# A change to a kernel

A Trainium2 kernel in Tile for eight cores. Each change is traced through the code before it is run; then its result is given, and at the end why.

## The inputs

From the reference program:

~~~python
D_MODEL = 1024
BATCH = 1
SEQ = 512
DEPTH = 1
D_PLE = 256
M_HEADS = 4
M_QK = 128
M_V = 256
M_WIDTH = M_HEADS * M_V
M_CHUNK = 64
CONV_W = 4
A_HEADS = 8
A_DH = 64
A_WIDTH = A_HEADS * A_DH
IDX_HEADS = 8
IDX_DH = 64
TOPK_MAX = 256
Q_BLOCK = 128
REL_BUCKETS = 32
REL_MAX_DIST = 128
D_MIX = M_WIDTH + A_WIDTH
EPS = 1e-6
PROJ_SIZES = [
    M_HEADS * M_QK,
    M_HEADS * M_QK,
    M_WIDTH,
    M_WIDTH,
    M_WIDTH,
    2 * M_HEADS,
    A_WIDTH,
    A_WIDTH,
    A_WIDTH,
    A_WIDTH,
    IDX_HEADS * IDX_DH,
    IDX_DH,
    IDX_HEADS,
]
PROJ_TOTAL = int(sum(PROJ_SIZES))
SPLIT_POINTS = [int(v) for v in np.cumsum(PROJ_SIZES)[:-1]]
kernel_name = "hybrid_mlstm_dsa_parallel_heads"
_drawn_inputs = setup_float32
def setup_float32(seed: int = 0) -> dict:
    key = jax.random.key(0)
    ks = jax.random.split(key, 16)
    f32 = jnp.float32
    x = jax.random.normal(ks[0], (BATCH, SEQ, D_MODEL), f32)
    p = jax.random.normal(ks[1], (DEPTH, BATCH, SEQ, D_PLE), f32)
    w_in = jax.random.normal(ks[2], (DEPTH, D_MODEL, PROJ_TOTAL), f32) * D_MODEL ** -0.5
    i_bias = 0.1 * jax.random.normal(ks[3], (DEPTH, M_HEADS), f32)
    f_bias = jnp.linspace(3.0, 6.0, M_HEADS, dtype=f32)[None] + 0.1 * jax.random.normal(ks[4], (DEPTH, M_HEADS), f32)
    b_gate = jnp.concatenate([i_bias, f_bias], axis=-1)
    conv_w = jax.random.normal(ks[5], (DEPTH, CONV_W, 2 * M_HEADS * M_QK), f32) * CONV_W ** -0.5
    w_out = jax.random.normal(ks[6], (DEPTH, D_MIX, D_MODEL), f32) * D_MIX ** -0.5
    norm_in = 1.0 + 0.1 * jax.random.normal(ks[7], (DEPTH, D_MODEL), f32)
    m_norm = 1.0 + 0.1 * jax.random.normal(ks[8], (DEPTH, M_WIDTH), f32)
    rel_bias = 0.5 * jax.random.normal(ks[9], (REL_BUCKETS, A_HEADS), f32)
    w_ple = jax.random.normal(ks[10], (DEPTH, D_PLE, D_MODEL), f32) * D_PLE ** -0.5
    w_ple_gate = jax.random.normal(ks[11], (DEPTH, D_MODEL, D_MODEL), f32) * D_MODEL ** -0.5
    norm_final = 1.0 + 0.1 * jax.random.normal(ks[12], (D_MODEL,), f32)
    return {"x": x, "p": p, "w_in": w_in, "b_gate": b_gate, "conv_w": conv_w, "w_out": w_out,
            "norm_in": norm_in, "m_norm": m_norm, "rel_bias": rel_bias, "w_ple": w_ple,
            "w_ple_gate": w_ple_gate, "norm_final": norm_final}
def setup_float32(seed=0):
    import zlib
    import numpy as np
    out = dict(_drawn_inputs(seed))
    spreads = {}
    factors = {}
    for name, (base, spread) in spreads.items():
        noise = np.random.default_rng([zlib.crc32(name.encode()), seed]).standard_normal(out[name].shape)
        drawn = base * np.exp(spread * noise) if base else spread * noise
        out[name] = __import__('jax').numpy.asarray(drawn.astype(out[name].dtype))
    for name, factor in factors.items():
        out[name] = (out[name] * factor).astype(out[name].dtype)
    return out
def setup_inputs():
    return {k: jnp.asarray(v).astype(jnp.bfloat16) for k, v in setup_float32(0).items()}
~~~

## The kernel

This version passes the check below. Lines that stand in the diff are not repeated here, as marked.

~~~python
import math
import numpy as np
from concourse import mybir
import concourse.bass as bass
from concourse.libnrt import PhysicalAddress, logical_to_physical_core_id
from concourse.replica_groups import get_cc_xor_peer_info
f32 = mybir.dt.float32
bf = mybir.dt.bfloat16
ALU = mybir.AluOpType
AF = mybir.ActivationFunctionType
AX = mybir.AxisListType
ET = mybir.EngineType
CORES = ("core_a", "core_b", "hbm")
EPS = 1e-6
BIG = 1e30
GRP = [list(range(8))]
def input_shard_spec():
    return {"p": (None, None, CORES, None), "x": (None, CORES, None), "m_norm": (None, CORES)}
def _bf16(a):
    import ml_dtypes
    return np.ascontiguousarray(a.astype(ml_dtypes.bfloat16))
def _constants():
    p = np.arange(128)
    ident = np.eye(128)
    sel = np.zeros((128, 2, 128))
    for j in range(2):
        for m in range(128):
            sel[64 * j + m % 64, j, m] = 1.0
    delta = (p[:, None] % 64 == np.arange(64)[None, :]).astype(np.float64)
    flip = (p[:, None] // 64 == p[None, :] // 64) & (p[:, None] % 64 == 63 - p[None, :] % 64)
    rowsel = np.zeros((128, 8, 128))
    for e in range(8):
        for part in range(3):
            rowsel[part * 8 + e, e, :] = 1.0
    cb = np.concatenate([ident, sel.reshape(128, 256), delta, flip.astype(np.float64)], axis=1)
    tri = (p[:, None] <= p[None, :]).astype(np.float64)
    swap = (p[:, None] == (p[None, :] + 64) % 128).astype(np.float64)
    pair = (p[:, None] % 64 == p[None, :] % 64).astype(np.float64)
    cf = np.concatenate([tri, swap], axis=1).astype(np.float32)
    dist = np.maximum(511 - np.arange(1024), 0)
    lg = np.log(np.maximum(dist, 1).astype(np.float32) / np.float32(16))
    large = 16 + (lg / np.float32(math.log(8.0)) * np.float32(16)).astype(np.int32)
    bucket = np.where(dist < 16, dist, np.minimum(large, 31))
    onehot = (np.arange(32)[:, None] == bucket[None, :]).astype(np.float64)
    half = p // 64
    t = p % 64
    mask = np.zeros((8, 128, 256))
    for c in range(8):
        s = half[:, None] * 256 + np.arange(256)[None, :]
        mask[c] = np.where(s <= (c * 64 + t)[:, None], 0.0, -BIG)
    return _bf16(cb), cf, pair.astype(np.float32), _bf16(onehot), _bf16(mask), _bf16(rowsel[0:24].reshape(24, 1024))
def kernel(tc, ins, outs):
    nc = tc.nc
    V, S, G, T = nc.vector, nc.scalar, nc.gpsimd, nc.tensor
    cb_np, cf_np, pair_np, oh_np, mask_np, rs_np = _constants()
    cb_d = nc.inline_tensor(cb_np, name="k_cb")
    cf_d = nc.inline_tensor(cf_np, name="k_cf")
    pair_d = nc.inline_tensor(pair_np, name="k_pair")
    oh_d = nc.inline_tensor(oh_np, name="k_oh")
    mask_d = nc.inline_tensor(mask_np, name="k_mask")
    rs_d = nc.inline_tensor(rs_np, name="k_rs")
    win = ins["w_in"][0]
    x_d = ins["x"][0]
    with tc.sbuf_pool(name="sb", bufs=1) as sb, \
            tc.sbuf_pool(name="wk", bufs=2) as wk, \
            tc.psum_pool(name="ps", bufs=4) as ps, \
            tc.tile_pool(name="dr", bufs=1, space=bass.MemoryType.DRAM) as drp:
        def mm_tile(shape, dt=f32, name="mm"):
            return ps.tile(shape, dt, name=name, tag="mm", bufs=4)
        def lg_tile(shape, dt=f32, name="lg"):
            return ps.tile(shape, dt, name=name, tag="lg", bufs=4)
        def st(shape, name, dt=bf):
            return sb.tile(shape, dt, name=name)
        def dma(out, in_):
            return nc.sync.dma_start(out=out, in_=in_)
        def wload(tile_ap, off, n):
            return dma(tile_ap, win[:, bass.ds(off, n)].rearrange("(k p) n -> p k n", p=128))
        ikr = st([128, 8, 64], "ikr")
        uT = st([128, 8, 512], "uT")
        uTv = uT[:].rearrange("p k (r t) -> p k r t", r=8)
        qr = st([128, 8, 64], "qr")
        kr = st([128, 9, 512], "kr")
        vr = st([128, 8, 4, 64], "vr")
        azr = st([128, 8, 64], "azr")
        hr = st([128, 8, 2, 64], "hr")
        qkx = st([128, 2, 512], "qkx")
        V.memset(qr[:], 0.0)
        evs = [st([128, 8, 256], "ev%d" % f) for f in range(2)]
        def after(inst, dep):
            tc.add_manual_dep(inst.ins, dep.ins.name, mybir.DependencyInfo(mybir.DependencyClass.Sync, mybir.DependencyReason.DATA), reason="queue order")
        with tc.manual_schedule(engines={ET.PE, ET.Activation, ET.DVE, ET.Pool, ET.SP}), \
# ... lines 92 to 97 stand in the diff
            pair = st([128, 128], "pair", f32)
            dma(pair[:], pair_d[:, :])
            sm8 = st([8, 128], "sm8")
            dma(sm8[:], ins["norm_in"][0].rearrange("(k p) -> k p", p=128))
            cb = st([128, 576], "cb")
            dma(cb[:], cb_d[:, :])
            ident = cb[:, 0:128]
            sel = cb[:, 128:384].rearrange("p (j m) -> p j m", j=2)
            delta = cb[:, 384:448]
            flip = cb[:, 448:576]
            wik = st([128, 8, 72], "wik")
            dma(wik[:], win[:, 6664:6736].rearrange("(k p) n -> p k n", p=128))
            wiq = st([128, 8, 512], "wiq")
            for q in range(2):
                dma(wiq[:, 4 * q:4 * q + 4, :], win[512 * q:512 * q + 512, 6152:6664].rearrange("(k p) n -> p k n", p=128))
            pid = nc.sync.partition_id()
            head = pid // 2
            gpid = nc.gpsimd.partition_id()
            ghead = gpid // 2
            oh = st([32, 576], "oh")
            dma(oh[:], oh_d[:, bass.ds(448 - pid * 64, 576)])
            rb = st([32, 8], "rb")
            dma(rb[:], ins["rel_bias"][:, :])
            maskc = st([128, 256], "maskc")
            dma(maskc[:], mask_d[bass.ds(pid, 1), :, :].rearrange("a p f -> (a p) f"))
# ... lines 123 to 129 stand in the diff
            iqbd = st([128, 4, 2, 64], "iqbd")
            G.memset(iqbd[:], 0.0)
            ones_b = st([128, 128], "ones_b")
            G.memset(ones_b[:], 1.0)
            pad = st([128, 515], "pad")
            G.memset(pad[:, 0:3], 0.0)
            qkscale = st([128, 1], "qkscale", f32)
            G.memset(qkscale[0:64], 0.125)
            G.memset(qkscale[64:128], 1.0)
            c1e18 = st([128, 1], "c1e18", f32)
            G.memset(c1e18[:], 1e-18)
            ones_f = st([128, 128], "ones_f", f32)
            zer = st([128, 512], "zer", f32)
            ssq = st([128, 1], "ssq", f32)
            rstd = st([128, 1], "rstd", f32)
            junk = st([128, 512], "junk")
            S.activation(out=junk[:], in_=x2[:], func=AF.Square, accum_out=ssq[:])
            ssp = mm_tile([128, 1], name="ssp")
            T.matmul(ssp[:], lhsT=pair[:], rhs=ssq[:], start=True, stop=True)
            gp = mm_tile([128, 8], bf, name="gp")
            T.transpose(gp[:], sm8[:, :], cb[0:8, 0:8])
            gcol = st([128, 8], "gcol", f32)
            V.tensor_scalar(out=rstd[:], in0=ssp[:], scalar1=1.0 / 1024, scalar2=EPS, op0=ALU.mult, op1=ALU.add)
            G.tensor_tensor(out=rstd[:], in0=rstd[:], in1=mhalf[:], op=ALU.pow)
            V.tensor_copy(gcol[:], gp[:])
            uo = st([128, 512], "uo")
            V.tensor_scalar(out=uo[:], in0=x2[:], scalar1=rstd[:], scalar2=None, op0=ALU.mult)
            tp = mm_tile([128, 4, 2, 64], bf, name="tp")
            for c in range(4):
                T.transpose(tp[:, c, :, :].rearrange("p a b -> p (a b)"), uo[:, 128 * c:128 * c + 128], ident)
            uTo = st([128, 8, 64], "uTo")
            V.tensor_tensor(out=uTo[:].rearrange("p (d c) t -> p d c t", d=2), in0=tp[:].rearrange("p c d t -> p d c t"),
                            in1=gcol[:].rearrange("p (d c) -> p d c", d=2).unsqueeze(3).broadcast_to([128, 2, 4, 64]), op=ALU.mult)
            ikp = mm_tile([128, 64], name="ikp")
            for k in range(8):
                for d in range(2):
                    T.matmul(ikp[64 * d:64 * d + 64, :], lhsT=wik[:, k, 0:64], rhs=uTo[:, k, :], start=k == 0, stop=k == 7)
            iko = st([128, 64], "iko")
# ... lines 168 to 174 stand in the diff
            for j in range(4):
                for k in range(8):
                    T.matmul(iqp[:, j, :], lhsT=wiq[:, k, 128 * j:128 * j + 128], rhs=uTo[:, k, :], start=k == 0, stop=k == 7)
            iwp = mm_tile([128, 4], name="iwp")
            for k in range(8):
                for d in range(2):
                    T.matmul(iwp[64 * d:64 * d + 64, :], lhsT=uTo[:, k, :], rhs=wik[:, k, 64 + d::2], start=k == 0, stop=k == 7)
            S.activation(out=iqbd[0:64, :, 0, :], in_=iqp[0:64], func=AF.Copy)
            V.tensor_copy(iqbd[64:128, :, 1, :], iqp[64:128])
            iws = st([128, 4], "iws", f32)
            V.tensor_scalar(out=iws[:], in0=iwp[:], scalar1=float(64 ** -0.5 * 8 ** -0.5), scalar2=None, op0=ALU.mult)
            wsel = st([128, 4, 64], "wsel")
            V.tensor_tensor(out=wsel[:], in0=delta.unsqueeze(1).broadcast_to([128, 4, 64]), in1=iws[:].unsqueeze(2).broadcast_to([128, 4, 64]), op=ALU.mult)
            bsb = st([8, 576], "bsb")
            for d in range(2):
# ... lines 190 to 207 stand in the diff
            rsl = st([24, 8, 128], "rsl")
# ... lines 209 to 236 stand in the diff
                T.matmul(qk[:], lhsT=iqbd[:, j, :, :], rhs=ikr[:], start=True, stop=True)
                if j % 2 == 0:
                    S.activation(out=rel[:, j, :], in_=qk[:], func=AF.Relu)
                else:
                    V.tensor_scalar(out=rel[:, j, :], in0=qk[:], scalar1=0.0, scalar2=None, op0=ALU.max)
            scp = mm_tile([128, 256], name="scp")
            for j in range(4):
                for hf in range(2):
                    T.matmul(scp[64 * hf:64 * hf + 64, :], lhsT=wsel[:, j, :], rhs=rel[:, j, 256 * hf:256 * hf + 256], start=j == 0, stop=j == 3)
            sc0 = st([128, 256], "sc0", f32)
            V.tensor_tensor(out=sc0[:], in0=scp[:], in1=maskc[:], op=ALU.add)
            L = st([128, 128], "L", f32)
            scw = st([128, 256], "scw", f32)
            def topk(r0, r1):
                for r in range(r0, r1):
                    src = sc0 if r == 0 else scw
                    V.max(out=L[:, 8 * r:8 * r + 8], in_=src[:])
                    if r < 15:
                        V.match_replace(out=scw[:], in_to_replace=L[:, 8 * r:8 * r + 8], in_values=src[:], imm_value=-3e38)
            def proj(w, name, m=128):
                pt = mm_tile([m, 512], name=name)
                for k in range(8):
                    T.matmul(pt[:], lhsT=w[:, k, :], rhs=uT[:, k, :], start=k == 0, stop=k == 7)
# ... lines 260 to 265 stand in the diff
            qs = qkT[0:64, :].rearrange("p (s f) -> p s f", s=8)
            for arm in tc.SwitchCoreId([ET.Pool], n=128):
                par = arm.logical & 1
# ... lines 269 to 329 stand in the diff
            res = st([128, 2, 8], "res", f32)
            G.tensor_copy(parts[:, 0, :], abv)
            G.tensor_tensor(out=res[:, 0, :], in0=abv, in1=parts[:, 0, :], op=ALU.subtract)
# ... lines 333 to 376 stand in the diff
                lg = lg_tile([128, 512], name="lg")
                T.matmul(lg[:], lhsT=qr[:, 2 * j:2 * j + 2, :], rhs=kr[:, 2 * j + 1, :], start=True, stop=False, skip_group_check=True)
                T.matmul(lg[:], lhsT=flip, rhs=bias[:, j, :], start=False, stop=True, skip_group_check=True)
                lgs.append(lg)
            PT = st([128, 4, 512], "PT")
            sts = []
            def stmm(i):
                w = 512 - 128 * i
                stt = mm_tile([128, 512], name="st")
                T.matmul(stt[:, 0:w], lhsT=km[:, 128 * i:128 * i + 128], rhs=qm[:, 128 * i:512], start=True, stop=True)
                sts.append(stt)
# ... lines 388 to 401 stand in the diff
            V.tensor_copy(mrg[:, 128:129], lsw[:, 127:128])
            thr = st([128, 1], "thr", f32)
            V.tensor_reduce(out=thr[:], in_=mrg[:], axis=AX.X, op=ALU.max)
# ... lines 405 to 422 stand in the diff
            feat = st([128, 12, 64], "feat")
            Ps = []
            hold = {}
            def soft(j):
                lgm = wk.tile([128, 512], f32, name="lgm", bufs=3)
                nmx = wk.tile([128, 1], f32, name="nmx", bufs=4)
                V.tensor_tensor_reduce(out=lgm[:], in0=lgs[j][:], in1=mkf[:], scale=-1.0, scalar=3e38, op0=ALU.add, op1=ALU.min, accum_out=nmx[:])
                P = wk.tile([128, 512], bf, name="P", bufs=4)
                sm = wk.tile([128, 1], f32, name="sm", bufs=4)
                S.activation(out=P[:], in_=lgm[:], func=AF.Exp, scale=-1.0, bias=nmx[:], accum_out=sm[:])
                Ps.append((P, sm))
            def scale(j):
                P, sm = Ps[j]
                V.reciprocal(out=sm[:], in_=sm[:])
                V.tensor_scalar(out=P[:], in0=P[:], scalar1=sm[:], scalar2=None, op0=ALU.mult)
            def transp(j):
                P, sm = Ps[j]
                pt_ = mm_tile([128, 4, 128], bf, name="ptp2")
                for c in range(4):
# ... lines 442 to 448 stand in the diff
                    V.tensor_copy(pts[:], hold[j][:])
                hold[j] = pts
            def av(j):
                for d in range(2):
                    h = 2 * j + d
# ... lines 454 to 496 stand in the diff
            evac(3, V)
            av(2)
            pT = st([128, 2, 64], "pT")
            ptp = mm_tile([128, 2, 64], bf, name="ptp")
            for k in range(2):
                T.transpose(ptp[:, k, :], po[:, 128 * k:128 * k + 128], cb[0:64, 0:64])
            S.activation(out=pT[:], in_=ptp[:], func=AF.Copy)
            av(3)
            hN = lg_tile([128, 512], name="hN")
            T.matmul(hN[:], lhsT=ident, rhs=x2[:], start=True, stop=False, skip_group_check=True)
# ... lines 507 to 512 stand in the diff
                    T.matmul(ssm[:, h, :], lhsT=ones_b[:], rhs=hr[:, 2 * h + e, 1, :], start=e == 0, stop=e == 1)
            rsm = st([128, 4, 64], "rsm", f32)
            S.activation(out=rsm[:], in_=ssm[:], func=AF.Ln, scale=1.0 / 256, bias=c1e18[:])
            S.activation(out=rsm[:], in_=rsm[:], func=AF.Exp, scale=-0.5)
            S.preload_act_table_set("exp_and_others")
# ... lines 518 to 529 stand in the diff
                for dh in range(2):
                    T.matmul(hN[64 * dh:64 * dh + 64, :], lhsT=feat[:, k, :], rhs=wout[:, k, 512 * dh:512 * dh + 512], start=False, stop=n_ == 7, skip_group_check=True)
            hb = st([128, 512], "hb")
            S.activation(out=hb[:, 0:256], in_=hN[:, 0:256], func=AF.Copy)
            V.tensor_copy(hb[:, 256:512], hN[:, 256:512])
            hTp = mm_tile([128, 4, 2, 64], bf, name="hTp")
            hT = st([128, 8, 64], "hT")
            for c in range(4):
                T.transpose(hTp[:, c, :, :].rearrange("p a b -> p (a b)"), hb[:, 128 * c:128 * c + 128], ident)
            for e in range(2):
                o_ = hT[:].rearrange("p (d c) t -> p c d t", d=2)[:, 2 * e:2 * e + 2]
                if e == 0:
                    S.activation(out=o_, in_=hTp[:, 0:2], func=AF.Copy)
                else:
                    V.tensor_copy(o_, hTp[:, 2:4])
            xp = st([128, 512], "xp", f32)
            V.tensor_tensor(out=xp[:], in0=hN[:], in1=pleh[:], op=ALU.add)
            gNs = [mm_tile([128, 256], name="gN") for _ in range(2)]
            for f in range(2):
                for k in (0, 1, 4, 5, 2, 3, 6, 7):
                    for dh in range(2):
                        T.matmul(gNs[f][64 * dh:64 * dh + 64, :], lhsT=hT[:, k, :], rhs=wg[:, k, 512 * dh + 256 * f:512 * dh + 256 * f + 256], start=k == 0, stop=k == 7)
            hp = st([128, 512], "hp", f32)
            th = st([128, 512], "th")
            s2 = st([128, 2], "s2", f32)
            for f in range(2):
                fs = slice(256 * f, 256 * f + 256)
                S.activation(out=th[:, fs], in_=gNs[f][:], func=AF.Tanh, scale=0.5)
                V.tensor_tensor(out=th[:, fs], in0=th[:, fs], in1=pleh[:, fs], op=ALU.mult)
                V.tensor_tensor(out=hp[:, fs], in0=th[:, fs], in1=xp[:, fs], op=ALU.add)
                S.activation(out=junk[:, fs], in_=hp[:, fs], func=AF.Square, accum_out=s2[:, f:f + 1])
            s2p = mm_tile([128, 1], name="s2p")
            for f in range(2):
                T.matmul(s2p[:], lhsT=pair[:], rhs=s2[:, f:f + 1], start=f == 0, stop=f == 1)
            r2 = st([128, 1], "r2", f32)
            V.tensor_scalar(out=r2[:], in0=s2p[:], scalar1=1.0 / 1024, scalar2=EPS, op0=ALU.mult, op1=ALU.add)
            G.tensor_tensor(out=r2[:], in0=r2[:], in1=mhalf[:], op=ALU.pow)
            on = st([128, 512], "on")
            for f in range(2):
                fs = slice(256 * f, 256 * f + 256)
                V.scalar_tensor_tensor(out=on[:, fs], in0=hp[:, fs], scalar=r2[:], in1=gfin[:, fs], op0=ALU.mult, op1=ALU.mult)
                n_o = bc(evs[f][:], on[:, fs], remote_sem=s_os[f], repeat="R p f -> S p R f")
                cc.wait_inc(s_os[f], n_o, acquire=[evs[f][:]])
            for f in range(2):
                for dh in range(2):
                    dma(outs[0][0].rearrange("(r t) d -> t r d", t=64)[:, :, 512 * dh + 256 * f:512 * dh + 256 * f + 256], evs[f][64 * dh:64 * dh + 64])
~~~

## The check

Each version is built for the chip and then run in the instruction-level simulator with its race detector on. The run must end, and the outputs must be finite and agree with the reference within bounds. A version can fail by a data race, a semaphore race, a deadlock, NaN or inf, wrong values, a read of memory that it has not written, or a refusal by the build. The simulator fills memory that was never written with NaN and refuses most reads of bytes that still belong to an earlier tile. Tile gives a tile its slot at its first write; tiles of one tag take their slots in the order in which the code first writes them, while other ready work may be reordered; a deadlock over slots is found when the kernel is built.

## Change 1, to the kernel above

~~~diff
--- before.py
+++ after.py
@@ -92,6 +92,8 @@
                 tc.collective(replica_groups=GRP, shared_outs=[ikr[:], uT[:], qr[:], kr[:], vr[:], azr[:], hr[:], qkx[:]] + [e[:] for e in evs], sems=10) as cc:
             s_ik, s_u, s_q, s_k, s_v, s_z, s_h, s_x, *s_os = cc.sems
             bc = cc.remote_dma_broadcast_einops
+            def token():
+                return G.memset(tokt[:], 0.0)
             x2 = st([128, 512], "x2")
             for dh in range(2):
                 (nc.scalar if dh else nc.sync).dma_start(out=x2[64 * dh:64 * dh + 64, :], in_=x_d[:, 512 * dh:512 * dh + 512])
@@ -123,7 +125,7 @@
             w2 = st([128, 8, 128], "w2")
             wload(w2[:, :, 0:64], pid * 64 + 4104, 64)
             wload(w2[:, :, 64:128], pid * 64 + 4616, 64)
-            S.preload_act_table_set("silu_and_others")
+            S.preload_act_table_set("natural_log_exp_and_others")
             mhalf = st([128, 1], "mhalf", f32)
             G.memset(mhalf[:], -0.5)
             tokt = st([128, 1], "tokt", f32)
@@ -168,7 +170,7 @@
             S.activation(out=iko[:], in_=ikp[:], func=AF.Copy)
             n_ik = bc(ikr[:], iko[:], remote_sem=s_ik, repeat="R p f -> S p R f")
             n_u = bc(uTv, uTo[:], remote_sem=s_u, repeat="R p k f -> S p k R f")
-            tok_u = G.memset(tokt[:], 0.0)
+            tok_u = token()
             cc.wait_inc(s_ik, n_ik, acquire=[ikr[:]])
             cc.wait_inc(s_u, n_u, acquire=[uT[:]])
             iqp = mm_tile([128, 4, 64], name="iqp")
@@ -190,18 +192,20 @@
                 bp = mm_tile([8, 288], name="bp")
                 T.matmul(bp[:], lhsT=rb[:], rhs=oh[:, 288 * d:288 * d + 288], start=True, stop=True)
                 S.activation(out=bsb[:, 288 * d:288 * d + 288], in_=bp[:], func=AF.Copy)
-            wqk = st([128, 8, 128], "wqk")
-            held = wload(wqk[:], head * 128 + (pid % 2) * 512, 128)
+            wv = st([128, 8, 200], "wv")
+            held = wload(wv[:, :, 0:128], pid * 128 + 1024, 128)
             after(held, tok_u)
-            small = st([5, 128], "small")
-            dma(small[0:4, :], ins["conv_w"][0][:, bass.ds(head * 128 + (pid % 2) * 512, 128)])
-            dma(small[4:5, :], ins["m_norm"][:, :])
-            wv = st([128, 8, 200], "wv")
-            wload(wv[:, :, 0:128], pid * 128 + 1024, 128)
             wload(wv[:, :, 128:192], pid * 64 + 5128, 64)
             dma(wv[:, :, 192:200], win[:, 4096:4104].rearrange("(k p) n -> p k n", p=128))
             bg = st([128, 8], "bg")
             dma(bg[:], ins["b_gate"][0:1, :].to_broadcast([128, 8]))
+            w3 = st([128, 8, 64], "w3")
+            wload(w3[:], pid * 64 + 5640, 64)
+            wqk = st([128, 8, 128], "wqk")
+            wload(wqk[:], head * 128 + (pid % 2) * 512, 128)
+            small = st([5, 128], "small")
+            dma(small[0:4, :], ins["conv_w"][0][:, bass.ds(head * 128 + (pid % 2) * 512, 128)])
+            dma(small[4:5, :], ins["m_norm"][:, :])
             cf = st([128, 256], "cf", f32)
             dma(cf[:], cf_d[:, :])
             tri, swap = cf[:, 0:128], cf[:, 128:256]
@@ -209,28 +213,15 @@
             dma(rsl[:].rearrange("p a b -> p (a b)"), rs_d[:, :])
             wz = st([128, 8, 128], "wz")
             wload(wz[:], pid * 128 + 3072, 128)
+            wo_ = st([128, 8, 128], "wo_")
             bdr = drp.tile([8, 576], bf, name="bdr")
-            dma(bdr[:], bsb[:])
             bias = st([128, 4, 512], "bias")
             b0 = bdr[:]
-            for d in range(2):
-                dma(bias[64 * d:64 * d + 64], bass.AP(tensor=b0.tensor, offset=b0.offset + 576 * d, ap=[[1, 64], [1152, 4], [1, 512]]))
-            w3 = st([128, 8, 64], "w3")
-            wload(w3[:], pid * 64 + 5640, 64)
-            wo_ = st([128, 8, 128], "wo_")
-            wload(wo_[:], pid * 128 + 2048, 128)
             po = st([64, 256], "po")
-            dma(po[:], ins["p"][0, 0])
             wple = st([128, 2, 1024], "wple")
-            dma(wple[:], ins["w_ple"][0].rearrange("(k p) n -> p k n", p=128))
             wout = st([128, 12, 1024], "wout")
-            for q in range(3):
-                dma(wout[:, 4 * q:4 * q + 4, :], ins["w_out"][0][512 * q:512 * q + 512, :].rearrange("(k p) n -> p k n", p=128))
+            wg = st([128, 8, 1024], "wg")
             gfin = st([128, 512], "gfin")
-            for dh in range(2):
-                dma(gfin[64 * dh:64 * dh + 64, :], ins["norm_final"][512 * dh:512 * dh + 512].unsqueeze(0).to_broadcast([64, 512]))
-            wg = st([128, 8, 1024], "wg")
-            dma(wg[:, 0:4, :], ins["w_ple_gate"][0][0:512, :].rearrange("(k p) n -> p k n", p=128))
             rel = st([128, 4, 512], "rel")
             for j in range(4):
                 qk = lg_tile([128, 512], name="qk")
@@ -260,6 +251,8 @@
                 return pt
             G.memset(ones_f[:], 1.0)
             G.memset(zer[:], 0.0)
+            def wpart(t, name, a, b):
+                return dma(t[:, a:b, :], ins[name][0][128 * a:128 * b, :].rearrange("(k p) n -> p k n", p=128))
             p2 = proj(w2, "p2")
             qkT = st([128, 512], "qkT")
             S.activation(out=qkT[:], in_=p2[:], func=AF.Copy, scale=qkscale[:])
@@ -269,61 +262,53 @@
                 hs = slice(64 * par, 64 * par + 64)
                 n_q = bc(qr[hs], qs, remote_sem=s_q, rearrange="R p S f -> S p R f")
                 n_k = bc(kr[hs, 1 - par:9 - par, :], qkT[64:128, :], remote_sem=s_k, repeat="R p f -> S p R f")
+            tok_k = token()
+            after(wload(wo_[:], pid * 128 + 2048, 128), tok_k)
             cc.wait_inc(s_q, n_q, acquire=[qr[:]])
             cc.wait_inc(s_k, n_k, acquire=[kr[:]])
-            topk(0, 12)
-            pq = proj(wqk, "pmq")
-            S.activation(out=pad[:, 3:515], in_=pq[:], func=AF.Copy)
-            colp = mm_tile([128, 16], bf, name="colp")
-            T.transpose(colp[:, 0:5], small[:, :], cb[0:5, 0:5])
-            cols = st([128, 5], "cols", f32)
-            S.activation(out=cols[:], in_=colp[:, 0:5], func=AF.Copy)
-            diag = st([128, 4, 128], "diag")
-            G.tensor_tensor(out=diag[:], in0=ident.unsqueeze(1).broadcast_to([128, 4, 128]),
-                            in1=cols[:, 0:4].unsqueeze(2).broadcast_to([128, 4, 128]), op=ALU.mult)
+            topk(0, 13)
             vm = st([128, 4, 192], "vm")
             gi = st([128, 4, 2], "gi", f32)
             g8 = st([128, 4, 8], "g8", f32)
-            def pvmm(i):
+            for i in range(4):
                 pv = mm_tile([128, 200], name="pv")
                 for k in range(8):
                     T.matmul(pv[:], lhsT=uT[:, k, 128 * i:128 * i + 128], rhs=wv[:, k, :], start=k == 0, stop=k == 7)
                 S.activation(out=g8[:, i, :], in_=pv[:, 192:200], func=AF.Copy)
                 S.activation(out=vm[:, i, :], in_=pv[:, 0:192], func=AF.Copy)
-            pvmm(0)
-            pvmm(1)
-            pc = mm_tile([128, 512], name="pc")
-            for j in range(4):
-                T.matmul(pc[:], lhsT=diag[:, j, :], rhs=pad[:, j:j + 512], start=j == 0, stop=j == 3)
-            qko = st([128, 512], "qko")
-            S.activation(out=qko[:], in_=pc[:], func=AF.Silu)
-            pvmm(2)
-            pvmm(3)
-            S.preload_act_table_set("natural_log_exp_and_others")
-            for arm in tc.SwitchCoreId([ET.Pool], n=128):
-                par = arm.logical & 1
-                peer = get_cc_xor_peer_info(arm.logical, 1, node_id_4=arm.node_id_4)
-                cc.remote_dma(qkx[:, par, :], qko[:], remote_sem=s_x, pid=peer.peer_pid, routing_id=peer.peer_routing_id, dma_engine_mask=peer.peer_dma_mask)
-                G.tensor_copy(qkx[:, par, :], qko[:])
-            cc.wait_inc(s_x, 16, acquire=[qkx[:]])
             G.tensor_tensor(out=gi[:].unsqueeze(3), in0=g8[:].rearrange("p i (a h) -> p i a h", a=2)[:, :, :, bass.ds(ghead, 1)],
                             in1=bg[:].rearrange("p (a h) -> p a h", a=2)[:, :, bass.ds(ghead, 1)].unsqueeze(1).broadcast_to([128, 4, 2, 1]), op=ALU.add)
+            n_v = bc(vr[:], vm[:, :, 128:192], remote_sem=s_v, repeat="R p a f -> S p R a f")
+            tok_v = token()
+            after(dma(bdr[:], bsb[:]), tok_v)
+            for d in range(2):
+                dma(bias[64 * d:64 * d + 64], bass.AP(tensor=b0.tensor, offset=b0.offset + 576 * d, ap=[[1, 64], [1152, 4], [1, 512]]))
+            cc.wait_inc(s_v, n_v, acquire=[vr[:]])
             fabs = st([128, 4], "fabs", f32)
             S.activation(out=fabs[:], in_=gi[:, :, 1], func=AF.Abs)
             S.activation(out=fabs[:], in_=fabs[:], func=AF.Exp, scale=-1.0)
             lf = st([128, 4], "lf", f32)
             S.activation(out=lf[:], in_=gi[:, :, 1], func=AF.Relu, scale=-1.0)
             S.activation(out=fabs[:], in_=fabs[:], func=AF.Ln, bias=1.0)
+            S.preload_act_table_set("silu_and_others")
             G.tensor_tensor(out=lf[:], in0=lf[:], in1=fabs[:], op=ALU.add)
-            n_v = bc(vr[:], vm[:, :, 128:192], remote_sem=s_v, repeat="R p a f -> S p R a f")
-            cc.wait_inc(s_v, n_v, acquire=[vr[:]])
-            pz = proj(wz, "pz")
+            p3 = proj(w3, "p3", 64)
+            azT = st([64, 512], "azT")
+            S.activation(out=azT[:], in_=p3[:], func=AF.Silu)
+            azs = azT[:].rearrange("p (s f) -> p s f", s=8)
             bp_ = mm_tile([128, 4], name="bcum")
             T.matmul(bp_[:], lhsT=tri, rhs=lf[:], start=True, stop=False, skip_group_check=True)
             for q in range(3):
                 T.matmul(bp_[:, q + 1:4], lhsT=ones_f[:], rhs=lf[:, 0:3 - q], start=False, stop=q == 2, skip_group_check=True)
             ab = st([128, 2, 4], "ab", f32)
             S.activation(out=ab[:, 1, :], in_=bp_[:], func=AF.Copy, scale=-1.0)
+            for arm in tc.SwitchCoreId([ET.Pool], n=128):
+                par = arm.logical & 1
+                n_z = bc(azr[64 * par:64 * par + 64], azs, remote_sem=s_z, rearrange="R p S f -> S p R f")
+            tok_z = token()
+            after(dma(po[:], ins["p"][0, 0]), tok_z)
+            wpart(wple, "w_ple", 0, 2)
+            cc.wait_inc(s_z, n_z, acquire=[azr[:]])
             G.tensor_tensor(out=ab[:, 0, :], in0=gi[:, :, 0], in1=ab[:, 1, :], op=ALU.subtract)
             abv = ab[:].rearrange("p e i -> p (e i)")
             parts = st([128, 3, 8], "parts")
@@ -333,44 +318,75 @@
             G.tensor_copy(parts[:, 1, :], res[:, 0, :])
             G.tensor_tensor(out=res[:, 1, :], in0=res[:, 0, :], in1=parts[:, 1, :], op=ALU.subtract)
             G.tensor_copy(parts[:, 2, :], res[:, 1, :])
-            p3 = proj(w3, "p3", 64)
+            colp = mm_tile([128, 16], bf, name="colp")
+            T.transpose(colp[:, 0:5], small[:, :], cb[0:5, 0:5])
+            cols = st([128, 5], "cols", f32)
+            S.activation(out=cols[:], in_=colp[:, 0:5], func=AF.Copy)
+            diag = st([128, 4, 128], "diag")
+            G.tensor_tensor(out=diag[:], in0=ident.unsqueeze(1).broadcast_to([128, 4, 128]),
+                            in1=cols[:, 0:4].unsqueeze(2).broadcast_to([128, 4, 128]), op=ALU.mult)
+            pq = proj(wqk, "pmq")
+            S.activation(out=pad[:, 3:515], in_=pq[:], func=AF.Copy)
             trp = mm_tile([24, 128], bf, name="trp")
             T.transpose(trp[:], parts[:].rearrange("p a b -> p (a b)"), ident)
             trs = st([24, 128], "trs")
             S.activation(out=trs[:], in_=trp[:], func=AF.Copy)
+            pz = mm_tile([128, 512], name="pz")
+            for k in range(4):
+                T.matmul(pz[:], lhsT=wz[:, k, :], rhs=uT[:, k, :], start=k == 0, stop=False)
+            pc = mm_tile([128, 512], name="pc")
+            for j in range(4):
+                T.matmul(pc[:], lhsT=diag[:, j, :], rhs=pad[:, j:j + 512], start=j == 0, stop=j == 3)
+            qko = st([128, 512], "qko")
+            S.activation(out=qko[:], in_=pc[:], func=AF.Silu)
             rows = []
             for e in range(2):
                 rw = lg_tile([128, 4, 128], name="rw")
                 for i in range(4):
                     T.matmul(rw[:, i, :], lhsT=rsl[:, 4 * e + i, :], rhs=trs[:], start=True, stop=True)
                 rows.append(rw[:].rearrange("p a b -> p (a b)"))
+            for k in range(4, 8):
+                T.matmul(pz[:], lhsT=wz[:, k, :], rhs=uT[:, k, :], start=False, stop=k == 7)
             lnc = st([128, 4], "lnc", f32)
             G.tensor_scalar(out=lnc[:], in0=ab[:, 0, :], scalar1=float(math.log(128 ** -0.5)), scalar2=None, op0=ALU.add)
+            mn4 = st([128, 1], "mn4", f32)
+            G.tensor_scalar(out=mn4[:], in0=cols[:, 4:5], scalar1=0.5, scalar2=None, op0=ALU.mult)
+            for arm in tc.SwitchCoreId([ET.Pool], n=128):
+                par = arm.logical & 1
+                peer = get_cc_xor_peer_info(arm.logical, 1, node_id_4=arm.node_id_4)
+                cc.remote_dma(qkx[:, par, :], qko[:], remote_sem=s_x, pid=peer.peer_pid, routing_id=peer.peer_routing_id, dma_engine_mask=peer.peer_dma_mask)
+                G.tensor_copy(qkx[:, par, :], qko[:])
+            tok_x = token()
+            after(wpart(wout, "w_out", 8, 10), tok_x)
+            for a in (10, 0, 2, 4, 6):
+                wpart(wout, "w_out", a, a + 2)
+            for dh in range(2):
+                dma(gfin[64 * dh:64 * dh + 64, :], ins["norm_final"][512 * dh:512 * dh + 512].unsqueeze(0).to_broadcast([64, 512]))
+            wpart(wg, "w_ple_gate", 0, 2)
+            cc.wait_inc(s_x, 16, acquire=[qkx[:]])
             M = st([128, 512], "M", f32)
             V.tensor_tensor_scan(out=M[:], data0=rows[0], data1=zer[:], initial=0.0, op0=ALU.max, op1=ALU.max)
-            topk(12, 16)
+            topk(13, 16)
             nm = st([128, 512], "nm", f32)
             S.activation(out=nm[:], in_=rows[1], func=AF.Copy)
             G.tensor_tensor(out=nm[:], in0=nm[:], in1=M[:], op=ALU.add)
+            sz = st([128, 512], "sz")
+            S.activation(out=sz[:], in_=pz[:], func=AF.Silu)
+            S.preload_act_table_set("exp_and_others")
             E = st([128, 4, 512], "E")
-            for i in range(4):
+            def expo(i):
                 S.activation(out=E[:, i, 128 * i:512], in_=M[:, 128 * i:512], func=AF.Exp, scale=-1.0, bias=lnc[:, i:i + 1])
                 dsl = E[:, i, 128 * i:128 * i + 128]
                 G.affine_select(out=dsl, in_=dsl, pattern=[[1, 128]], compare_op=ALU.is_ge, fill=0.0, base=0, channel_multiplier=-1)
+            expo(0)
+            expo(1)
+            poo = proj(wo_, "poo")
+            to = st([128, 512], "to")
+            S.activation(out=to[:], in_=poo[:], func=AF.Tanh, scale=0.5)
+            expo(2)
+            expo(3)
             em = st([128, 512], "em", f32)
             S.activation(out=em[:], in_=nm[:], func=AF.Exp, scale=-1.0)
-            S.preload_act_table_set("silu_and_others")
-            azT = st([64, 512], "azT")
-            S.activation(out=azT[:], in_=p3[:], func=AF.Silu)
-            azs = azT[:].rearrange("p (s f) -> p s f", s=8)
-            for arm in tc.SwitchCoreId([ET.Pool], n=128):
-                par = arm.logical & 1
-                n_z = bc(azr[64 * par:64 * par + 64], azs, remote_sem=s_z, rearrange="R p S f -> S p R f")
-            cc.wait_inc(s_z, n_z, acquire=[azr[:]])
-            sz = st([128, 512], "sz")
-            S.activation(out=sz[:], in_=pz[:], func=AF.Silu)
-            S.preload_act_table_set("exp_and_others")
-            poo = proj(wo_, "poo")
             qm, km = qkx[:, 0, :], qkx[:, 1, :]
             lgs = []
             def lgmm(j):
@@ -388,14 +404,14 @@
             def ptmul(i):
                 w = 512 - 128 * i
                 V.tensor_tensor(out=PT[:, i, 128 * i:512], in0=sts[i][:, 0:w], in1=E[:, i, 128 * i:512], op=ALU.mult)
-            lsw = lg_tile([128, 128], name="lsw")
+            lgmm(0)
+            lsw = mm_tile([128, 128], name="lsw")
+            mkp = mm_tile([128, 512], name="mkp")
             T.matmul(lsw[:], lhsT=swap, rhs=L[:], start=True, stop=True)
             stmm(0)
             stmm(1)
+            lgmm(1)
             stmm(2)
-            stmm(3)
-            for j in range(2):
-                lgmm(j)
             mrg = st([128, 129], "mrg", f32)
             V.tensor_tensor(out=mrg[:, 0:127], in0=lsw[:, 126::-1], in1=L[:, 0:127], op=ALU.min)
             V.tensor_copy(mrg[:, 127:128], L[:, 127:128])
@@ -405,18 +421,15 @@
             V.tensor_scalar(out=thr[:], in0=thr[:], scalar1=-0.1 * BIG, scalar2=None, op0=ALU.max)
             msk = st([128, 256], "msk")
             V.tensor_scalar(out=msk[:], in0=sc0[:], scalar1=thr[:], scalar2=-BIG, op0=ALU.is_lt, op1=ALU.mult)
-            mkp = mm_tile([128, 512], name="mkp")
             for d in range(2):
                 T.matmul(mkp[:, 256 * d:256 * d + 256], lhsT=sel[:, d, :], rhs=msk[:], start=True, stop=True)
             mkf = st([128, 512], "mkf")
             S.activation(out=mkf[:], in_=mkp[:], func=AF.Copy)
-            ptmul(0)
-            ptmul(1)
+            stmm(3)
             lgmm(2)
-            to = st([128, 512], "to")
-            S.activation(out=to[:], in_=poo[:], func=AF.Tanh, scale=0.5)
-            mn4 = st([128, 1], "mn4", f32)
-            G.tensor_scalar(out=mn4[:], in0=cols[:, 4:5], scalar1=0.5, scalar2=None, op0=ALU.mult)
+            lgmm(3)
+            for i in range(4):
+                ptmul(i)
             gt = st([128, 512], "gt")
             G.tensor_scalar(out=gt[:], in0=to[:], scalar1=1.0, scalar2=mn4[:], op0=ALU.add, op1=ALU.mult)
             G.tensor_tensor(out=gt[:], in0=gt[:], in1=sz[:], op=ALU.mult)
@@ -442,7 +455,7 @@
                     T.transpose(pt_[:, c, :], P[:, 128 * c:128 * c + 128], ident)
                 hold[j] = pt_
             def evac(j, eng):
-                pts = wk.tile([128, 4, 128], bf, name="pts")
+                pts = wk.tile([128, 4, 128], bf, name="pts", bufs=4)
                 if eng is S:
                     S.activation(out=pts[:], in_=hold[j][:], func=AF.Copy)
                 else:
@@ -454,43 +467,42 @@
                     for c in range(4):
                         T.matmul(haT[64 * d:64 * d + 64, j, :], lhsT=vr[:, h, c, :], rhs=hold[j][:, c, 64 * d:64 * d + 64], start=c == 0, stop=c == 3)
             soft(0)
-            ptmul(2)
-            ptmul(3)
-            soft(1)
             den = mm_tile([128, 512], name="den")
             for i in range(4):
                 T.matmul(den[:, 128 * i:512], lhsT=ones_b[:], rhs=PT[:, i, 128 * i:512], start=i == 0, stop=i == 3, skip_group_check=True)
+            dn = st([128, 512], "dn", f32)
             num = mm_tile([128, 512], name="num")
             for i in range(4):
                 T.matmul(num[:, 128 * i:512], lhsT=vm[:, i, 0:128], rhs=PT[:, i, 128 * i:512], start=i == 0, stop=i == 3, skip_group_check=True)
-            dn = st([128, 512], "dn", f32)
             S.activation(out=dn[:], in_=den[:], func=AF.Abs)
-            scale(0)
-            transp(0)
+            soft(1)
             hg = st([128, 8, 2, 64], "hg")
             nq = st([128, 512], "nq", f32)
             S.activation(out=nq[:], in_=num[:], func=AF.Square)
             V.scalar_tensor_tensor(out=dn[:], in0=em[:], scalar=float(math.exp(28.0)), in1=dn[:], op0=ALU.min, op1=ALU.max)
             S.activation(out=dn[:], in_=dn[:], func=AF.Square, scale=1e-3)
-            lgmm(3)
+            V.tensor_tensor(out=hg[:, :, 0, :], in0=num[:].rearrange("p (s f) -> p s f", s=8), in1=gt[:].rearrange("p (s f) -> p s f", s=8), op=ALU.mult)
+            scale(0)
+            transp(0)
+            V.tensor_tensor(out=hg[:, :, 1, :], in0=nq[:].rearrange("p (s f) -> p s f", s=8), in1=dn[:].rearrange("p (s f) -> p s f", s=8), op=ALU.add)
+            n_h = bc(hr[:].rearrange("p r a f -> p r (a f)"), hg[:].rearrange("p s a f -> p s (a f)"), remote_sem=s_h, rearrange="R p S f -> S p R f")
+            tok_h = token()
+            after(wpart(wg, "w_ple_gate", 2, 4), tok_h)
+            wpart(wg, "w_ple_gate", 4, 6)
+            wpart(wg, "w_ple_gate", 6, 8)
+            cc.wait_inc(s_h, n_h, acquire=[hr[:]])
+            soft(2)
+            evac(0, S)
+            haT = lg_tile([128, 4, 64], name="haT")
             scale(1)
             transp(1)
-            V.tensor_tensor(out=hg[:, :, 0, :], in0=num[:].rearrange("p (s f) -> p s f", s=8), in1=gt[:].rearrange("p (s f) -> p s f", s=8), op=ALU.mult)
-            evac(0, S)
-            V.tensor_tensor(out=hg[:, :, 1, :], in0=nq[:].rearrange("p (s f) -> p s f", s=8), in1=dn[:].rearrange("p (s f) -> p s f", s=8), op=ALU.add)
-            n_h = bc(hr[:].rearrange("p r a f -> p r (a f)"), hg[:].rearrange("p s a f -> p s (a f)"), remote_sem=s_h, rearrange="R p S f -> S p R f")
-            tok_h = G.memset(tokt[:], 0.0)
-            cc.wait_inc(s_h, n_h, acquire=[hr[:]])
-            after(dma(wg[:, 4:8, :], ins["w_ple_gate"][0][512:1024, :].rearrange("(k p) n -> p k n", p=128)), tok_h)
-            soft(2)
+            soft(3)
             S.preload_act_table_set("natural_log_exp_and_others")
-            soft(3)
-            haT = lg_tile([128, 4, 64], name="haT")
             evac(1, V)
+            av(0)
             scale(2)
-            av(0)
+            transp(2)
             av(1)
-            transp(2)
             evac(2, S)
             scale(3)
             transp(3)
@@ -507,6 +519,12 @@
             for d in range(2):
                 sl = slice(64 * d, 64 * d + 64)
                 V.tensor_tensor(out=feat[sl, 8:12, :], in0=haT[sl], in1=azr[sl, d::2, :], op=ALU.mult)
+            plp = mm_tile([128, 512], name="plp")
+            for k in range(2):
+                for dh in range(2):
+                    T.matmul(plp[64 * dh:64 * dh + 64, :], lhsT=pT[:, k, :], rhs=wple[:, k, 512 * dh:512 * dh + 512], start=k == 0, stop=k == 1)
+            pleh = st([128, 512], "pleh")
+            S.activation(out=pleh[:], in_=plp[:], func=AF.Copy, scale=0.5)
             ssm = mm_tile([128, 4, 64], name="ssm")
             for h in range(4):
                 for e in range(2):
@@ -518,12 +536,6 @@
             for k in range(8, 12):
                 for dh in range(2):
                     T.matmul(hN[64 * dh:64 * dh + 64, :], lhsT=feat[:, k, :], rhs=wout[:, k, 512 * dh:512 * dh + 512], start=False, stop=False, skip_group_check=True)
-            plp = mm_tile([128, 512], name="plp")
-            for k in range(2):
-                for dh in range(2):
-                    T.matmul(plp[64 * dh:64 * dh + 64, :], lhsT=pT[:, k, :], rhs=wple[:, k, 512 * dh:512 * dh + 512], start=k == 0, stop=k == 1)
-            pleh = st([128, 512], "pleh")
-            S.activation(out=pleh[:], in_=plp[:], func=AF.Copy, scale=0.5)
             for e in range(2):
                 V.tensor_tensor(out=feat[:, e:8:2, :], in0=hr[:, e::2, 0, :], in1=rsm[:], op=ALU.mult)
             for n_, k in enumerate((0, 2, 4, 6, 1, 3, 5, 7)):
~~~

### Trace

1. Hunks in order.
 - `token()` wraps `G.memset(tokt[:], 0.0)`.
 - The first table preload becomes natural_log_exp.
 - `tok_u` now comes from `token()`.
 - SP loads reorder: `wv`, `bg`, `w3`, `wqk`, `small`. `held` is now the `wv` load.
 - The loads of `bdr`, `bias`, `wo_`, `po`, `wple`, `wout`, `wg` and `gfin` leave their old place.
 - `wpart` is added.
 - The large middle hunk sends in the order q/k, v, z, x. `pz` is split around `pc`, and top-k breaks at 13.
 - `lsw` moves from tag "lg" to "mm". The `lgmm`, `stmm` and `ptmul` calls reorder.
 - `pts` gets bufs=4.
 - The softmax, `den`, `num` and `hg` section reorders, and `plp` moves ahead of `ssm`.

2. Is every removed load reissued in full?
 - `wout`: `wpart(wout, "w_out", 8, 10)` plus `for a in (10, 0, 2, 4, 6)` covers k = 8-9, 10-11, 0-1, 2-3, 4-5, 6-7. That is all 12; the last row bound is 128*12 = 1536 = D_MIX.
 - `wg`: 0-2 after `tok_x`, then 2-4, 4-6, 6-8 after `tok_h`, so all 8.
 - `wple` is 0-2, rows 0..256.
 - `wo_`, `bdr`, both halves of `bias`, `po` and both halves of `gfin` each reappear. `w3`, `wqk` and `small` are moved up.
 
 No weight is left unwritten. Each load precedes its readers in the code, so the ordinary tile dependencies apply.

3. New names. `token` closes over `tokt`, created by `tokt = st([128, 1], "tokt", f32)` before the first call at `tok_u`. `mn4` reads `cols[:, 4:5]`, which the `colp` block above it writes. `to` is written from `poo` before `gt`. `azs` is defined before the z arms. `pleh` is written before `xp`. All resolve.

4. Can a token hang SP, whose later DMAs sit behind the waiting one?
 - `tok_k` follows the q/k broadcast, which needs `qkT` from `p2` and `w2`; `w2` is loaded early.
 - `tok_v` needs `vm` and `gi`, hence `wv`, `bg` and `uT`. The first two are issued before `wo_`, the first load held on `tok_k`.
 - `tok_z` needs `azT`, from `w3`, also issued earlier.
 - `tok_x` needs `qko`: `wqk`, `small`, `cb`, `cf` for `tri`, and on TensorE's way `trp`, then half of `pz` from `wz`. All are issued before `wo_`.
 - `tok_h` needs `hg`: `wo_` (after `tok_k`), and `bias` (after `tok_v`) for the logits TensorE runs first.
 
 No token needs a load queued behind itself. The SP chain has no cycle.

5. Pool in code order: v broadcast, `tok_v`, wait s_v, `lf` add, z arms, `tok_z`, wait s_z, `ab`, `parts`, `diag`, `lnc`, `mn4`, x arms, `tok_x`, wait s_x.
 - The z arms need `azT`. ACT reaches that Silu after the `Ln` on `fabs`, and TensorE runs `p3` before `bcum`. `bcum` needs `lf`, which Pool adds before the z arms.
 - ACT then copies `ab[:, 1, :]`, and Pool makes `parts`. TensorE does `colp`, `pmq`, `trp`.
 - `diag` needs `cols` from ACT, whose copy comes after the `ab` copy.
 
 Every core sends each message before it waits for the same one, so the waits do not interlock. Each semaphore still has one send and one wait.

6. The "mm" slots, four banks, over the middle.
 - After `pv` x4: `p3`, `bcum`, `colp`, `pmq` take four. `trp` needs a slot freed by `azT`; `pz` one freed by the `ab` copy; `pc` one freed by the `cols` copy.
 - `poo` needs one freed by the `pad` copy. All of these ACT reads come earlier than anything depending on the new tile.
 - `pz` stays open while `pc` and the two `rw` tiles run. Does a `start` there clear its bits? The Trainium skill's PSUM page limits the clear to the output's own 2 KiB bank and written quadrants. Live tiles hold separate banks, so the second half, `start=False`, still accumulates.

7. The tail of "mm", with slots given at first write: `lsw`, `st0`, `st1`, `st2`, `mkp`, `st3`.
 - `lsw`, `st0` and `st1` use slots released by `trs`, `qko` and `sz`. `st2` takes the one released by the `to` Tanh; that Tanh depends on none of them.
 - `mkp` takes `lsw`'s bank, released after the `mrg` reads. `msk`, its operand, follows those reads anyway.
 - `st3` then waits for `mkf` to read `mkp`. ACT reaches `mkf` after `em`, needing nothing from `st3`. VectorE's `ptmul(0)` comes later.
 - Were `mkp` reserved at its `mm_tile` call, `st2` would wait for `lsw`, which `mrg` still releases.
 - With `st3` in `mkp`'s bank, `den`, `num`, `pt0` and `pt1` take the banks freed by `ptmul`.

8. The "lg" slots: `qk` x4, `rw` x2, `lg0`..`lg3`, `haT`, `hN`. `lg0` and `lg1` take old `qk` banks; `lg2` waits for the scan on `rows[0]`, `lg3` for the `nm` copy of `rows[1]`. Both reads precede `msk`. `haT` waits for `soft(0)` and `hN` for `soft(1)`, both ahead on VectorE. With `lsw` gone from the tag there is one tile fewer.

9. The softmax order.
 - VectorE: `soft(0)`, `soft(1)`, `dn` max, `hg` 0, `scale(0)`, `hg` 1, `soft(2)`, `scale(1)`, `soft(3)`, `evac(1)`, `scale(2)`.
 - TensorE: `transp(0)`, `transp(1)`, `av(0)`, `transp(2)`, `av(1)`, `transp(3)`.
 - ACT: Exp 0, Abs, Exp 1, `nq`, `dn` Square, Exp 2, `evac(0)`, Exp 3, `evac(2)`.
 - `av(0)` needs `evac(0)`, which needs only `transp(0)`. `evac(1, V)` needs `transp(1)`, which needs `scale(1)` before it. `evac(2, S)` needs `transp(2)`, which needs `scale(2)`.
 
 It is acyclic. `P`, `pts` and `sm` have four buffers, and the fourth `lgm` reuses the first after Exp 0.

10. Top-k: rounds 0..12 then 13..15; round 0 reads `sc0`, later rounds `scw`, and the last replace is at r = 14. `L` columns 0..127 are all written before `lsw`. The scan between them touches neither `scw` nor `L`.

11. Table sets. Abs, Exp, Relu and Ln run under natural_log_exp; Silu x3 under silu; Exp and Tanh under exp_and_others. Square now also runs under natural_log_exp. The Trainium skill's ScalarE page says the back end places a load before any activation that needs one, so a missing function costs time only.

12. Space: `pts` grows by two buffers of 1 KiB per partition. The printed tiles come to roughly 170 KiB of about 208 KiB.

13. Send sources `vm`, `azT`, `qko` and `hg` are single tiles with their own names, and nothing printed rewrites them after the send. `azr`, `vr` and `qkx` are read only after their `acquire` waits. The left-out arm line near `hs` is untouched by the diff.

14. Weighing: no cycle, missing load or bank clash was found. The riskiest new access is `st3` waiting on `mkp`'s bank, closed by `S.activation(out=mkf[:], in_=mkp[:], func=AF.Copy)`, which depends on nothing behind `st3`. The forecast is a pass, with some residue on how the builder handles the tokens after the switch arms.

Verdict before the run: it passes the check (chance of passing: 86 in 100).

### Result

The version passed the check.

## Why change 1 passed

A near version read memory that it had not written, or went out of bounds:

~~~text
concourse.bass_interp.WorkerFailure: Worker process crashed during simulation: 1 (exit code 1), 2 (exit code 1), 3 (exit code 1), 4 (exit code 1), 5 (exit code 1), 6 (exit code 1), 7 (exit code 1), 8 (exit code 1)
Worker 1 raised RuntimeError: Attempt to read data for sbuf tensor wo__292 (id: 53) accessed memory that's uninitialized
(The other workers' errors are in this exception's `raised`, and on stderr.)
~~~

From that version to this one (the hunks that bear on the fault; one other is left out):

~~~diff
--- before.py
+++ after.py
@@ -262,4 +264,5 @@
                 n_k = bc(kr[hs, 1 - par:9 - par, :], qkT[64:128, :], remote_sem=s_k, repeat="R p f -> S p R f")
             tok_k = token()
+            after(wload(wo_[:], pid * 128 + 2048, 128), tok_k)
             cc.wait_inc(s_q, n_q, acquire=[qr[:]])
             cc.wait_inc(s_k, n_k, acquire=[kr[:]])
@@ -278,4 +281,7 @@
             n_v = bc(vr[:], vm[:, :, 128:192], remote_sem=s_v, repeat="R p a f -> S p R a f")
             tok_v = token()
+            after(dma(bdr[:], bsb[:]), tok_v)
+            for d in range(2):
+                dma(bias[64 * d:64 * d + 64], bass.AP(tensor=b0.tensor, offset=b0.offset + 576 * d, ap=[[1, 64], [1152, 4], [1, 512]]))
             cc.wait_inc(s_v, n_v, acquire=[vr[:]])
             fabs = st([128, 4], "fabs", f32)
@@ -301,4 +307,6 @@
                 n_z = bc(azr[64 * par:64 * par + 64], azs, remote_sem=s_z, rearrange="R p S f -> S p R f")
             tok_z = token()
+            after(dma(po[:], ins["p"][0, 0]), tok_z)
+            wpart(wple, "w_ple", 0, 2)
             cc.wait_inc(s_z, n_z, acquire=[azr[:]])
             G.tensor_tensor(out=ab[:, 0, :], in0=gi[:, :, 0], in1=ab[:, 1, :], op=ALU.subtract)
@@ -350,4 +358,10 @@
                 G.tensor_copy(qkx[:, par, :], qko[:])
             tok_x = token()
+            after(wpart(wout, "w_out", 8, 10), tok_x)
+            for a in (10, 0, 2, 4, 6):
+                wpart(wout, "w_out", a, a + 2)
+            for dh in range(2):
+                dma(gfin[64 * dh:64 * dh + 64, :], ins["norm_final"][512 * dh:512 * dh + 512].unsqueeze(0).to_broadcast([64, 512]))
+            wpart(wg, "w_ple_gate", 0, 2)
             cc.wait_inc(s_x, 16, acquire=[qkx[:]])
             M = st([128, 512], "M", f32)
@@ -474,4 +488,7 @@
             n_h = bc(hr[:].rearrange("p r a f -> p r (a f)"), hg[:].rearrange("p s a f -> p s (a f)"), remote_sem=s_h, rearrange="R p S f -> S p R f")
             tok_h = token()
+            after(wpart(wg, "w_ple_gate", 2, 4), tok_h)
+            wpart(wg, "w_ple_gate", 4, 6)
+            wpart(wg, "w_ple_gate", 6, 8)
             cc.wait_inc(s_h, n_h, acquire=[hr[:]])
             soft(2)
@@ -525,21 +542,4 @@
                 for dh in range(2):
                     T.matmul(hN[64 * dh:64 * dh + 64, :], lhsT=feat[:, k, :], rhs=wout[:, k, 512 * dh:512 * dh + 512], start=False, stop=n_ == 7, skip_group_check=True)
-            def wpart(t, name, a, b):
-                return dma(t[:, a:b, :], ins[name][0][128 * a:128 * b, :].rearrange("(k p) n -> p k n", p=128))
-            wload(wo_[:], pid * 128 + 2048, 128)
-            after(dma(bdr[:], bsb[:]), tok_v)
-            for d in range(2):
-                dma(bias[64 * d:64 * d + 64], bass.AP(tensor=b0.tensor, offset=b0.offset + 576 * d, ap=[[1, 64], [1152, 4], [1, 512]]))
-            after(dma(po[:], ins["p"][0, 0]), tok_z)
-            wpart(wple, "w_ple", 0, 2)
-            after(wpart(wout, "w_out", 8, 10), tok_x)
-            for a in (10, 0, 2, 4, 6):
-                wpart(wout, "w_out", a, a + 2)
-            for dh in range(2):
-                dma(gfin[64 * dh:64 * dh + 64, :], ins["norm_final"][512 * dh:512 * dh + 512].unsqueeze(0).to_broadcast([64, 512]))
-            wpart(wg, "w_ple_gate", 0, 2)
-            after(wpart(wg, "w_ple_gate", 2, 4), tok_h)
-            wpart(wg, "w_ple_gate", 4, 6)
-            wpart(wg, "w_ple_gate", 6, 8)
             hb = st([128, 512], "hb")
             S.activation(out=hb[:, 0:256], in_=hN[:, 0:256], func=AF.Copy)
~~~

The change could most easily break where it takes the loads of `wo_`, `bdr`, `bias`, `po`, `wple`, `wout`, `gfin` and `wg` from their early place and holds them on Pool tokens. Tile orders a read after a write only if the write is traced first. In the passing version `after(wload(wo_[:], pid * 128 + 2048, 128), tok_k)` stands ahead of `poo = proj(wo_, "poo")`, so the matmuls wait for that DMA. The other groups likewise stand ahead of their readers.

The near version put the whole group after the `hN` matmuls. There `poo = proj(wo_, "poo")` came first in program order, nothing had written `wo_`, and the later load could only follow that read. The message names this buffer: `wo__292`, "accessed memory that's uninitialized". That `wo_` is the first bad read to be reported comes from the message; later reads of `bias` or `wout` would likely have failed too (not run).

The moved DMAs also form no cycle: no token's send depends on a load queued behind that token on SP. `cc.wait_inc` holds no engine by default, so Pool reaches the tokens.

On a chip. No chip run of this version is shown, and a pass in the simulator leaves that open.

The trace in hindsight. Step 2 decided it: "Each load precedes its readers in the code" is the condition the near version breaks for `wo_`. Step 4 closes the SP cycle. Step 2 is false where it says that `wqk` and `small` are moved up: only `w3` is, while those two now come after `wv` and `bg`, still ahead of their readers.

Step 5 is false where it lists "wait s_v", "wait s_z" and "wait s_x" in Pool's order: `cc.wait_inc` executes nothing by default; later accesses to the acquired buffers wait. Its conclusion stands.

Step 12 is false: "roughly 170 KiB". The printed tiles total about 187 KiB per partition (36 shared, about 88 of inputs, weights and early tiles, about 63 of later work tiles), still under about 208.

Step 13 is false where it speaks of a left-out arm line near `hs`: every line of that arm is printed, as the kernel's text or as context in the diff.

Step 7's slot for `st3` assumes that `mkp`'s release serves it, which rests on the allocator; a slot from `ptmul(0)` would also be acyclic. The pass settles the doubt over tokens after the switch arms.

To carry over. When loads are moved later and tied to a token, check for each buffer that its load still stands before its first reader in program order, and that the token depends on no load queued behind it on the same engine.
